# A change to a kernel

A Trainium2 kernel in Tile for eight cores. Each change is traced through the code before it is run; then its result is given, and at the end why.

## The inputs

From the reference program:

~~~python
D_MODEL = 1024
BATCH = 1
SEQ = 256
DEPTH = 2
N_MIXERS = 2
N_CONV_LAYERS = (DEPTH + 1) // 2
N_ATTN_LAYERS = DEPTH // 2
N_HEADS = 16
HEAD_DIM = D_MODEL // N_HEADS
MOBA_BLOCK = 256
MOBA_TOP_K = 3
Q_CHUNK = 64
CONV_WIDTH = 31
D_FF = 4 * D_MODEL
N_MOD = 6
EPS = 1e-6
kernel_name = "hybrid_conv_moba_adaln_trunk"
_drawn_inputs = setup_float32
def setup_float32(seed: int = 0) -> dict:
    key = jax.random.key(0)
    ks = iter(jax.random.split(key, 32))
    nrm = lambda shape, s: jax.random.normal(next(ks), shape, jnp.float32) * s
    D = D_MODEL
    return {
        "x": nrm((BATCH, SEQ, D), 1.0),
        "c": nrm((BATCH, D), 1.0),
        "ada_w": nrm((DEPTH, D, N_MOD * D), 0.5 * D ** -0.5),
        "ada_b": nrm((DEPTH, N_MOD * D), 0.02),
        "mix_norm_g": 1.0 + nrm((DEPTH, D), 0.1),
        "mlp_norm_g": 1.0 + nrm((DEPTH, D), 0.1),
        "conv_w_in": nrm((N_CONV_LAYERS, D, 2 * D), D ** -0.5),
        "conv_b_in": nrm((N_CONV_LAYERS, 2 * D), 0.02),
        "conv_dw": nrm((N_CONV_LAYERS, CONV_WIDTH, D), CONV_WIDTH ** -0.5),
        "conv_dw_b": nrm((N_CONV_LAYERS, D), 0.02),
        "conv_ln_g": 1.0 + nrm((N_CONV_LAYERS, D), 0.1),
        "conv_ln_b": nrm((N_CONV_LAYERS, D), 0.02),
        "conv_w_out": nrm((N_CONV_LAYERS, D, D), D ** -0.5),
        "conv_b_out": nrm((N_CONV_LAYERS, D), 0.02),
        "attn_w_qkv": nrm((N_ATTN_LAYERS, D, 3 * D), D ** -0.5),
        "attn_q_norm_g": 1.0 + nrm((N_ATTN_LAYERS, HEAD_DIM), 0.1),
        "attn_k_norm_g": 1.0 + nrm((N_ATTN_LAYERS, HEAD_DIM), 0.1),
        "attn_w_o": nrm((N_ATTN_LAYERS, D, D), D ** -0.5),
        "mlp_w1": nrm((DEPTH, D, D_FF), D ** -0.5),
        "mlp_w2": nrm((DEPTH, D_FF, D), D_FF ** -0.5),
    }
def setup_float32(seed=0):
    import zlib
    import numpy as np
    out = dict(_drawn_inputs(seed))
    spreads = {}
    factors = {'conv_b_in': 8.0,
     'conv_dw_b': 7.632,
     'conv_ln_b': 8.0,
     'conv_b_out': 8.0,
     'attn_q_norm_g': 8.0,
     'attn_k_norm_g': 6.435}
    for name, (base, spread) in spreads.items():
        noise = np.random.default_rng([zlib.crc32(name.encode()), seed]).standard_normal(out[name].shape)
        drawn = base * np.exp(spread * noise) if base else spread * noise
        out[name] = __import__('jax').numpy.asarray(drawn.astype(out[name].dtype))
    for name, factor in factors.items():
        out[name] = (out[name] * factor).astype(out[name].dtype)
    return out
def setup_inputs():
    return {k: jnp.asarray(v).astype(jnp.bfloat16) for k, v in setup_float32(0).items()}
~~~

## The kernel

This version passes the check below. Lines that stand in the diff are not repeated here, as marked.

~~~python
import numpy as np
import ml_dtypes
import concourse.bass as bass
from concourse import mybir
from concourse.masks import make_identity
BF = mybir.dt.bfloat16
F32 = mybir.dt.float32
ALL = ("core_a", "core_b", "hbm")
A = mybir.ActivationFunctionType
OP = mybir.AluOpType
AX = mybir.AxisListType
ET = mybir.EngineType
G8 = [list(range(8))]
EPS = 1e-6
def input_shard_spec():
    return {
        "c": (None, ALL),
        "ada_w": (None, ALL, None),
        "conv_dw": (None, None, ALL),
        "conv_dw_b": (None, ALL),
        "mlp_w1": (None, None, ALL),
        "mlp_w2": (None, ALL, None),
    }
def _alibi_rows():
    slopes = (2.0 ** (-8.0 * np.arange(1, 17) / 16)).astype(np.float32)
    full = slopes[:, None] * np.arange(256, dtype=np.float32)[None, :]
    parts, rest = [], full.copy()
    for _ in range(3):
        h = rest.astype(ml_dtypes.bfloat16)
        parts.append(h)
        rest = rest - h.astype(np.float32)
    rows = np.stack(parts, 0)
    return np.concatenate([rows[:, :, 0:128], rows], axis=2).reshape(3, 16 * 384)
def kernel(tc, ins, outs):
    nc = tc.nc
    P = 128
    with tc.sbuf_pool(name="sb", bufs=1) as sb, tc.psum_pool(name="psp", bufs=1) as psp:
        with tc.manual_schedule(engines={ET.SP, ET.PE, ET.DVE, ET.Activation, ET.Pool}):
            _emit(tc, nc, ins, outs, sb, psp, P)
def _emit(tc, nc, ins, outs, sb, psp, P):
    V, S, T, G = nc.vector, nc.scalar, nc.tensor, nc.gpsimd
    def tile(shape, dt, name, tag=None):
        return sb.tile(shape, dt, name=name, tag=tag or name)
    cnt = [0]
    def psum(shape, dt, tag):
        cnt[0] += 1
        return psp.tile(shape, dt, tag=tag, name=f"{tag}_{cnt[0]}")
    def exchange(pieces):
        with tc.collective(replica_groups=G8, shared_outs=[d for d, _, _, _ in pieces], sems=len(pieces)) as cc:
            incs = []
            for i, (d, s_, p, kind) in enumerate(pieces):
                incs.append(cc.remote_dma_broadcast_einops(d, s_, remote_sem=cc.sems[i], **{kind: p}))
            for i, (d, _, _, _) in enumerate(pieces):
                cc.wait_inc(cc.sems[i], incs[i], acquire=[d])
    def gate(loads, ev):
        for ld in loads:
# ... lines 57 to 87 stand in the diff
    G.dma_start(out=vb[8:16, :], in_=kp("conv_ln_b"))
    G.dma_start(out=vb[16:24, :], in_=kp("conv_b_out"))
    G.dma_start(out=vb[24:40, :], in_=kp("mlp_norm_g"))
    for i, nme in enumerate(("attn_q_norm_g", "attn_k_norm_g")):
        G.dma_start(out=vb[40 + i:41 + i, :].rearrange("o (h d) -> o h d", h=2), in_=ins[nme][:].unsqueeze(1).to_broadcast([1, 2, 64]))
    cmask = tile([P, P], BF, "cmask")
    G.memset(cmask[:], 0.0)
    G.affine_select(out=cmask[:], in_=cmask[:], compare_op=OP.is_ge, fill=-1e30, base=0,
                    pattern=[[-1, P]], channel_multiplier=1)
    plus8 = tile([P, 96], F32, "plus8")
    V.memset(plus8[:], 0.0)
    for c0 in (8, 32, 56, 80):
        V.memset(plus8[:, c0:c0 + 8], 0.125)
    ones = tile([P, 256], BF, "ones")
    V.memset(ones[:], 1.0)
    onesm = tile([P, P], BF, "onesm")
    V.memset(onesm[:], 1.0 / 1024)
    bones = tile([P, P], BF, "bones")
    V.memset(bones[:], 0.0)
    V.memset(bones[0:64, 0:64], 1.0 / 64)
    V.memset(bones[64:128, 64:128], 1.0 / 64)
    epst = tile([P, 1], F32, "epst")
    V.memset(epst[:], EPS)
    upad = tile([P, 286], BF, "upad")
    V.memset(upad[:, 0:30], 0.0)
    ones3 = tile([3, P], BF, "ones3")
    V.memset(ones3[:], 1.0)
    identf = tile([P, P], F32, "identf")
    V.tensor_copy(out=identf[:], in_=ident[:])
    pw = psum([P, 512], F32, "pW")
    def warm(n):
        for _ in range(n):
            T.matmul(pw[:, 0:256], lhsT=ident[:], rhs=ones[:], start=True, stop=True)
# ... lines 121 to 126 stand in the diff
    table(LNEXP)
    pva = psum([P, 1024], BF, "pA")
    T.transpose(pva[:, 0:112], va[:], ident[0:112, 0:112])
    vac = tile([P, 112], F32, "vac")
    V.tensor_copy(out=vac[:], in_=pva[:, 0:112])
    ab8 = tile([P, 96], F32, "ab8")
    V.scalar_tensor_tensor(out=ab8[:], in0=vac[:, 0:96], scalar=0.125, in1=plus8[:], op0=OP.mult, op1=OP.add)
    mixg = lambda l: vac[:, 96 + l * 8:104 + l * 8]
    pvd = psum([P, 1024], BF, "pB")
    T.transpose(pvd[:, 0:32], vd[:], ident[0:32, 0:32])
    dwc = tile([P, 32], BF, "dwc")
# ... lines 138 to 169 stand in the diff
    kb = tile([3, 768], BF, "kb")
    alibi_d = nc.inline_tensor(_alibi_rows(), name="alibi_rows")
    nc.sync.dma_start(out=kb[:], in_=alibi_d[:, bass.ds(pid * 768, 768)])
# ... lines 173 to 180 stand in the diff
            T.transpose(ptx[k // 4][:, k % 4, t * P:(t + 1) * P], xt[:, t, k * P:(k + 1) * P], ident[:])
    sq = tile([P, 3, 1024], BF, "sqx")
    ssx = tile([P, 3], F32, "ssx")
    rsx = tile([P, 2], F32, "rsx")
    S.activation(out=sq[:, 0, :], in_=xt[:, 0, :], func=A.Square, accum_out=ssx[:, 0:1])
    V.scalar_tensor_tensor(out=sq[:, 1, 0:512], in0=xt[:, 1, 512:1024], scalar=1.0, in1=xt[:, 1, 512:1024], op0=OP.mult, op1=OP.mult, accum_out=ssx[:, 2:3])
    S.activation(out=sq[:, 2, 0:512], in_=xt[:, 1, 0:512], func=A.Square, accum_out=ssx[:, 1:2])
    mods_sum("a")
    amul0 = tile([P, 8], F32, "amul0")
    V.tensor_tensor(out=amul0[:], in0=mod(0, 1), in1=mixg(0), op=OP.mult)
    shb0 = tile([P, 8], BF, "shb0")
    V.tensor_copy(out=shb0[:], in_=mod(0, 0))
    h0 = tile([P, 8, 256], BF, "h0")
    def evac0(k, eng):
        pt = ptx[k // 4][:, k % 4, :]
        if eng is V:
            V.tensor_scalar(out=h0[:, k, :], in0=pt, scalar1=amul0[:, k:k + 1], scalar2=None, op0=OP.mult)
        else:
            S.activation(out=h0[:, k, :], in_=pt, func=A.Copy, scale=amul0[:, k:k + 1])
# ... lines 200 to 210 stand in the diff
    for h in (1, 0):
        if h == 0:
            pg = psum([P, 512], F32, "pF")
            for k in range(8):
                T.matmul(pg[:, 0:256], lhsT=wci[:, k, 1, :], rhs=h0[:, k, :], start=k == 0, stop=k == 7)
            prs = psum([P, 512], F32, "pC")
            for t in range(2):
                T.matmul(prs[:, t * P:(t + 1) * P], lhsT=rsx[:, t:t + 1].to_broadcast([P, P]), rhs=identf[:], start=True, stop=True)
        for k in range(8):
            T.matmul(pcs[:, h:h + 1], lhsT=wci[:, k, h, :], rhs=shb0[:, k:k + 1], start=k == 0, stop=k == 7)
    bi = tile([P, 2], F32, "bi")
    V.tensor_copy(out=bi[:], in_=pvi[:, 0:2])
    cin = tile([P, 2], F32, "cin")
    V.tensor_tensor(out=cin[:, 1:2], in0=pcs[:, 1:2], in1=bi[:, 1:2], op=OP.add)
    rsb0 = tile([P, 256], F32, "rsb0")
    S.copy(out=rsb0[:], in_=prs[:, 0:256])
    pa = psum([P, 512], F32, "pG")
    for k in range(8):
        T.matmul(pa[:, 0:256], lhsT=wci[:, k, 0, :], rhs=h0[:, k, :], start=k == 0, stop=k == 7)
    gs = tile([P, 256], F32, "gs")
    V.tensor_tensor(out=gs[:], in0=pg[:, 0:256], in1=rsb0[:], op=OP.mult)
    sg = tile([P, 256], F32, "sg")
# ... lines 233 to 253 stand in the diff
    V.tensor_copy(out=vbc[:], in_=pvb[:, 0:42])
    lng, lnb, bout = vbc[:, 0:8], vbc[:, 8:16], vbc[:, 16:24]
    mlpg = lambda l: vbc[:, 24 + l * 8:32 + l * 8]
    pxo = psum([P, 8, 32], BF, "pB")
    for k in range(8):
        T.transpose(pxo[:, k, :], xo[:, k * P:(k + 1) * P], ident[0:32, 0:32])
    xres = tile([P, 8, 32], F32, "xres")
# ... lines 261 to 280 stand in the diff
    V.tensor_tensor(out=var[:], in0=psq[:, 0:32], in1=msq[:], op=OP.subtract)
    V.tensor_scalar(out=var[:], in0=var[:], scalar1=0.0, scalar2=None, op0=OP.max)
# ... lines 283 to 290 stand in the diff
    V.tensor_tensor(out=z[:], in0=z[:], in1=cb(lnb), op=OP.add)
    vv = tile([P, 8, 32], BF, "vv")
    S.activation(out=vv[:], in_=z[:], func=A.Silu)
    table(LNEXP)
    def proj_norm(w, rhs, xb, g1, amul, nm, exch):
        g1A = tile([P, 8], F32, "g1A" + nm)
        V.tensor_tensor(out=g1A[:], in0=g1, in1=amul, op=OP.mult)
        xbA = tile([P, 8, 32], F32, "xbA" + nm)
        V.tensor_tensor(out=xbA[:], in0=xb[:], in1=cb(amul), op=OP.mult)
        py = [psum([P, 4, 32], F32, t) for t in ("pG", "pF")]
        xr = tile([P, 8, 32], F32, "x" + nm)
        xa = tile([P, 8, 32], BF, "xa" + nm)
        tmp = tile([P, 8, 32], F32, "tm" + nm)
        for i in range(2):
            for m in range(4 * i, 4 * i + 4):
                for k in range(8):
                    T.matmul(py[i][:, m % 4, :], lhsT=w[:, k, m * P:(m + 1) * P], rhs=rhs[:, k, :], start=k == 0, stop=k == 7)
        for i in range(2):
            s = slice(4 * i, 4 * i + 4)
            V.tensor_tensor(out=tmp[:, s, :], in0=py[i][:], in1=cb(g1A[:, s], 4), op=OP.mult)
            ev = V.tensor_tensor(out=xa[:, s, :], in0=tmp[:, s, :], in1=xbA[:, s, :], op=OP.add)
        for i in range(2):
# ... lines 313 to 319 stand in the diff
        for i in range(2):
            S.activation(out=s2[:, 4 * i:4 * i + 4, :], in_=xr[:, 4 * i:4 * i + 4, :], func=A.Square)
        ps = psum([P, 512], F32, "pE")
# ... lines 323 to 335 stand in the diff
        pr_ = psum([P, 512], F32, tag)
        for m in range(n):
            for k in range(8):
                T.matmul(pr_[:, m:m + 1], lhsT=w(k, m), rhs=shb[:, k:k + 1], start=k == 0, stop=k == 7)
        col = tile([P, n], F32, "col" + nm)
        V.tensor_copy(out=col[:], in_=pr_[:, 0:n])
        return col
    PIECES = ((0, 4), (4, 6), (6, 8))
    def mlp(l, hg, rsb, col, nm, before_out, during):
        hid = tile([P, 4, 256], BF, "hid" + nm)
        pms = [psum([P, 2, 256], F32, t) for t in ("pA", "pB")]
        for kh in range(2):
            for m in range(4):
# ... lines 349 to 360 stand in the diff
        po = [psum([P, 2, 256], F32, t) for t in ("pC", "pD", "pE", "pF")]
        slot = lambda m: po[m % 4][:, m // 4, :]
        def evac(m):
            i = [i for i, (a, b) in enumerate(PIECES) if a <= m < b][0]
            src = slot(m).rearrange("p (s t) -> p s t", s=8)
            dst = hp[i][:, :, m - PIECES[i][0], :]
            if m == 7:
                V.tensor_scalar(out=dst[:, 0:4, :], in0=src[:, 0:4, :], scalar1=g2[:, m:m + 1], scalar2=None, op0=OP.mult)
                return S.activation(out=dst[:, 4:8, :], in_=src[:, 4:8, :], func=A.Copy, scale=g2[:, m:m + 1])
            if m % 2 == 0:
                return S.activation(out=dst, in_=src, func=A.Copy, scale=g2[:, m:m + 1])
            return V.tensor_scalar(out=dst, in0=src, scalar1=g2[:, m:m + 1], scalar2=None, op0=OP.mult)
        for k in range(4):
            for m in range(4):
                T.matmul(slot(m), lhsT=w2[l][:, k, m * P:(m + 1) * P], rhs=hid[:, k, :], start=k == 0, stop=k == 3)
        for m in range(4):
            evac(m)
        for m in range(4, 8):
            for k in range(4):
# ... lines 380 to 391 stand in the diff
    V.tensor_tensor(out=amul1[:], in0=mod(0, 4), in1=mlpg(0), op=OP.mult)
    gb = tile([P, 8], F32, "gb")
    V.tensor_tensor(out=gb[:], in0=mod(0, 2), in1=bout, op=OP.mult)
    xb = tile([P, 8, 32], F32, "xb")
    V.tensor_tensor(out=xb[:], in0=xres[:], in1=cb(gb[:]), op=OP.add)
    cols = {}
    def during1():
        cols[1] = shift_cols(mod(0, 3), lambda k, m: w1[0][:, k, m * P:(m + 1) * P], 4, "1", "pC")
        warm(6)
    x1, hg1, rsb1, ev = proj_norm(wout, vv, xb, mod(0, 2), amul1[:], "1", during1)
    wqkv = tile([P, 8, 3, P], BF, "wqkv")
    def load_qkv(h):
        return nc.sync.dma_start(out=wqkv[:, :, h, :], in_=ins["attn_w_qkv"][0, :, bass.ds(pid * 128 + h * 1024, 128)].rearrange("(k p) n -> p k n", p=P))
# ... lines 405 to 510 stand in the diff
    def during4():
        cols[3] = shift_cols(mod(1, 3), lambda k, m: w1[1][:, k, m * P:(m + 1) * P], 4, "3", "pC")
        warm(6)
# ... lines 514 to 530 stand in the diff
~~~

## The check

Each version is built for the chip and then run in the instruction-level simulator with its race detector on. The run must end, and the outputs must be finite and agree with the reference within bounds. A version can fail by a data race, a semaphore race, a deadlock, NaN or inf, wrong values, a read of memory that it has not written, or a refusal by the build. The simulator fills memory that was never written with NaN and refuses most reads of bytes that still belong to an earlier tile. Tile gives a tile its slot at its first write; tiles of one tag take their slots in the order in which the code first writes them, while other ready work may be reordered; a deadlock over slots is found when the kernel is built. The race detector takes semaphore waits and drains, with what follows from them, as order. Queue order serves between TensorE's matmuls and transposes, except in the row-tile case below; on another engine it does not order a compute instruction's write after an earlier compute instruction's read, whatever the distance. It also counts as data races, when nothing orders them, two engines on one PSUM bank and 32-partition quadrant, reads included; two matmuls from different row tiles of one tiling mode into one bank and quadrant; and two Pool instructions in which different Q7 cores both read or both write the same 16 partitions, the cores being counted from each operand's start partition. A wait on an engine's compute instruction covers its earlier compute instructions. Most reads of SBUF or PSUM bytes last written under another tensor's name are refused, padding included.

## Change 1, to the kernel above

~~~diff
--- before.py
+++ after.py
@@ -57,31 +57,31 @@
             tc.add_manual_dep(ld.ins, ev.ins.name, mybir.DependencyInfo(mybir.DependencyClass.Sync, mybir.DependencyReason.DATA), reason="pace loads")
     table = S.preload_act_table_set
     SILU, LNEXP, SIGM = "silu_and_others", "natural_log_exp_and_others", "sigmoid_and_others"
-    ct = tile([P, 1], BF, "ct")
-    nc.sync.dma_start(out=ct[:], in_=ins["c"][0].rearrange("(p o) -> p o", o=1))
     adaw = tile([P, 2, 6144], BF, "adaw")
     def load_ada(l, j0, j1):
         return nc.sync.dma_start(out=adaw[:, l, j0 * P:j1 * P], in_=ins["ada_w"][l, :, j0 * P:j1 * P])
     load_ada(0, 0, 16)
+    ct = tile([P, 1], BF, "ct")
+    S.dma_start(out=ct[:], in_=ins["c"][0].rearrange("(p o) -> p o", o=1))
     va = tile([112, P], BF, "va")
-    S.dma_start(out=va[0:96, :], in_=ins["ada_b"][:].rearrange("l (k p) -> (l k) p", p=P))
-    S.dma_start(out=va[96:112, :], in_=ins["mix_norm_g"][:].rearrange("l (k p) -> (l k) p", p=P))
+    nc.sync.dma_start(out=va[0:96, :], in_=ins["ada_b"][:].rearrange("l (k p) -> (l k) p", p=P))
     vd = tile([32, P], BF, "vd")
     S.dma_start(out=vd[0:31, :], in_=ins["conv_dw"][0])
+    S.dma_start(out=vd[31:32, :], in_=ins["conv_dw_b"][:])
+    S.dma_start(out=va[96:112, :], in_=ins["mix_norm_g"][:].rearrange("l (k p) -> (l k) p", p=P))
     xt = tile([P, 2, 1024], BF, "xt")
     for t in range(2):
         nc.sync.dma_start(out=xt[:, t, :], in_=ins["x"][0, t * P:(t + 1) * P, :])
     pid = nc.sync.partition_id()
-    vi = tile([2, P], BF, "vi")
-    nc.sync.dma_start(out=vi[:], in_=ins["conv_b_in"][0].rearrange("(h c) -> h c", h=2)[:, bass.ds(pid * 128, 128)])
     wci = tile([P, 8, 2, P], BF, "wci")
     def load_ci(q, h):
         src = ins["conv_w_in"][0].rearrange("(k p) (h n) -> p k h n", p=P, h=2)
         return nc.sync.dma_start(out=wci[:, 4 * q:4 * q + 4, h, :], in_=src[:, 4 * q:4 * q + 4, h, bass.ds(pid * 128, 128)])
     load_ci(0, 1)
+    vi = tile([2, P], BF, "vi")
+    nc.sync.dma_start(out=vi[:], in_=ins["conv_b_in"][0].rearrange("(h c) -> h c", h=2)[:, bass.ds(pid * 128, 128)])
     ident = tile([P, P], BF, "ident")
     make_identity(nc, ident[:])
-    G.dma_start(out=vd[31:32, :], in_=ins["conv_dw_b"][:])
     vb = tile([48, P], BF, "vb")
     kp = lambda nme: ins[nme][:].rearrange("l (k p) -> (l k) p", p=P)
     G.dma_start(out=vb[0:8, :], in_=kp("conv_ln_g"))
@@ -121,6 +121,7 @@
     def rsqrt(out, in_):
         S.activation(out=out, in_=in_, func=A.Ln, bias=epst[0:in_.shape[0], :])
         return S.activation(out=out, in_=out, func=A.Exp, scale=-0.5)
+    warm(12)
     table(SILU)
     cond = tile([P, 1], BF, "cond")
     S.activation(out=cond[:], in_=ct[:], func=A.Silu)
@@ -138,32 +139,34 @@
     V.tensor_copy(out=dwc[:], in_=pvd[:, 0:32])
     dwb = tile([P, 1], F32, "dwb")
     V.tensor_copy(out=dwb[:], in_=pvd[:, 31:32])
-    dg = tile([P, 31, P], BF, "dg")
+    dg = tile([P, 20, P], BF, "dg")
+    dg2 = tile([P, 11, P], BF, "dg2")
     def diag(j0, j1):
         V.tensor_tensor(out=dg[:, j0:j1, :], in0=ident[:].unsqueeze(1).to_broadcast([P, j1 - j0, P]),
                         in1=dwc[:, j0:j1].unsqueeze(2).to_broadcast([P, j1 - j0, P]), op=OP.mult)
     mods = tile([P, 96], F32, "mods")
     mod = lambda l, j: mods[:, l * 48 + j * 8:l * 48 + j * 8 + 8]
     mparts = {}
-    def gemv(name, l, j0, j1, tag):
-        n = j1 - j0
+    def gemv(name, cols, tag):
+        c0, c1 = cols
+        n = c1 - c0
         pm = psum([P, 512], F32, tag)
-        for j in range(n):
-            T.matmul(pm[:, j:j + 1], lhsT=adaw[:, l, (j0 + j) * P:(j0 + j + 1) * P], rhs=cond[:], start=True, stop=True)
-        c0 = l * 48 + j0
+        for i, c in enumerate(range(c0, c1)):
+            l, j = c // 48, c % 48
+            T.matmul(pm[:, i:i + 1], lhsT=adaw[:, l, j * P:(j + 1) * P], rhs=cond[:], start=True, stop=True)
         part = tile([P, n], F32, "mp" + name)
-        ev = V.tensor_tensor(out=part[:], in0=pm[:, 0:n], in1=ab8[:, c0:c0 + n], op=OP.add)
+        ev = V.tensor_tensor(out=part[:], in0=pm[:, 0:n], in1=ab8[:, c0:c1], op=OP.add)
         allp = tile([P, 8, n], F32, "ma" + name)
-        mparts[name] = (part, allp, c0, n)
-        exchange([(allp[:], part[:], "R p f -> S p R f", "repeat")])
-        return ev
+        mparts[name] = (allp, c0, n)
+        return (allp[:], part[:], "R p f -> S p R f", "repeat"), ev
     def mods_sum(name):
-        _, allp, c0, n = mparts[name]
+        allp, c0, n = mparts[name]
         V.tensor_reduce(out=mods[:, c0:c0 + n], in_=allp[:].rearrange("p r f -> p f r"), axis=AX.X, op=OP.add)
-    diag(0, 4)
-    ev = gemv("a", 0, 0, 16, "pC")
-    loads = [load_ci(1, 1), load_ci(0, 0), load_ci(1, 0)]
-    gate(loads[:1], ev)
+    diag(0, 2)
+    piece, ev = gemv("a", (0, 16), "pC")
+    exchange([piece])
+    lds = [load_ci(1, 1), load_ci(0, 0), load_ci(1, 0)]
+    gate(lds[:1], ev)
     load_ada(0, 16, 40)
     xo = tile([32, 1024], BF, "xo")
     nc.sync.dma_start(out=xo[:], in_=ins["x"][0, bass.ds(pid * 32, 32), :])
@@ -173,8 +176,10 @@
     wout = tile([P, 8, 1024], BF, "wout", "wo")
     def load_k(dst, src, q, n):
         return nc.sync.dma_start(out=dst[:, q * n:(q + 1) * n, :], in_=src.rearrange("(k p) n -> p k n", p=P)[:, q * n:(q + 1) * n, :])
-    for q in range(2):
-        load_k(wout, ins["conv_w_out"][0], q, 2)
+    for q in range(5):
+        load_k(wout, ins["conv_w_out"][0], q, 1)
+    G.tensor_tensor(out=dg2[:], in0=ident[:].unsqueeze(1).to_broadcast([P, 11, P]),
+                    in1=dwc[:, 20:31].unsqueeze(2).to_broadcast([P, 11, P]), op=OP.mult)
     ptx = [psum([P, 4, 256], BF, "pD"), psum([P, 4, 256], BF, "pE")]
     for t in range(2):
         for k in range(8):
@@ -200,11 +205,14 @@
     evac0(0, V)
     V.tensor_tensor(out=ssx[:, 1:2], in0=ssx[:, 1:2], in1=ssx[:, 2:3], op=OP.add)
     rl_ = tile([P, 2], F32, "rlx")
+    evac0(1, S)
+    evac0(3, S)
     S.activation(out=rl_[:], in_=ssx[:, 0:2], func=A.Ln, bias=epst[:], scale=1.0 / 1024)
     S.activation(out=rsx[:], in_=rl_[:], func=A.Exp, scale=-0.5)
     table(SIGM)
-    for k, e in ((1, V), (2, V), (3, V), (4, V), (5, S), (6, V), (7, S)):
-        evac0(k, e)
+    for k in (2, 4, 5, 6, 7):
+        evac0(k, V)
+    diag(2, 11)
     pvi = psum([P, 1024], BF, "pA")
     T.transpose(pvi[:, 0:2], vi[:], ident[0:2, 0:2])
     pcs = psum([P, 512], F32, "pB")
@@ -233,21 +241,27 @@
     S.activation(out=sg[:], in_=gs[:], func=A.Sigmoid, bias=cin[:, 1:2])
     table(LNEXP)
     V.tensor_tensor(out=cin[:, 0:1], in0=pcs[:, 0:1], in1=bi[:, 0:1], op=OP.add)
-    diag(4, 16)
     as_ = tile([P, 256], F32, "as_")
     V.tensor_tensor(out=as_[:], in0=pa[:, 0:256], in1=rsb0[:], op=OP.mult)
     V.scalar_tensor_tensor(out=upad[:, 30:286], in0=as_[:], scalar=cin[:, 0:1], in1=sg[:], op0=OP.add, op1=OP.mult)
-    diag(16, 31)
-    pc = psum([P, 512], F32, "pD")
-    for j in range(31):
-        T.matmul(pc[:, 0:256], lhsT=dg[:, j, :], rhs=upad[:, j:j + 256], start=j == 0, stop=j == 30)
+    diag(11, 20)
     u2 = tile([P, 256], BF, "u2")
     ut = tile([P, 8, 32], BF, "ut")
-    V.tensor_scalar(out=u2[:, 0:128], in0=pc[:, 0:128], scalar1=dwb[:], scalar2=None, op0=OP.add)
-    ev = S.activation(out=u2[:, 128:256], in_=pc[:, 128:256], func=A.Identity, bias=dwb[:])
-    exchange([(ut[:], u2[:].rearrange("p (s t) -> p s t", s=8), "R p S t -> S p R t", "rearrange")])
-    loads = [load_k(wout, ins["conv_w_out"][0], q, 2) for q in range(2, 4)]
-    gate(loads[:1], ev)
+    for hf in range(2):
+        t0 = 128 * hf
+        pc = psum([P, 512], F32, ("pD", "pE")[hf])
+        for j in range(31):
+            w = dg[:, j, :] if j < 20 else dg2[:, j - 20, :]
+            T.matmul(pc[:, 0:128], lhsT=w, rhs=upad[:, t0 + j:t0 + j + 128], start=j == 0, stop=j == 30)
+        if hf == 0:
+            V.tensor_scalar(out=u2[:, 0:128], in0=pc[:, 0:128], scalar1=dwb[:], scalar2=None, op0=OP.add)
+        else:
+            evu = S.activation(out=u2[:, 128:256], in_=pc[:, 0:128], func=A.Identity, bias=dwb[:])
+    piece, ev = gemv("b", (16, 40), "pC")
+    exchange([(ut[:], u2[:].rearrange("p (s t) -> p s t", s=8), "R p S t -> S p R t", "rearrange"), piece])
+    gate([load_k(wout, ins["conv_w_out"][0], 5, 1)], evu)
+    lds = [load_k(wout, ins["conv_w_out"][0], q, 1) for q in (6, 7)]
+    gate(lds[:1], ev)
     pvb = psum([P, 1024], BF, "pA")
     T.transpose(pvb[:, 0:42], vb[0:42, :], ident[0:42, 0:42])
     vbc = tile([P, 42], F32, "vbc")
@@ -261,20 +275,21 @@
     V.tensor_copy(out=xres[:], in_=pxo[:])
     qkg = tile([P, 1], F32, "qkg")
     V.scalar_tensor_tensor(out=qkg[:], in0=vbc[:, 40:41], scalar=0.125, in1=vbc[:, 41:42], op0=OP.mult, op1=OP.mult)
-    gemv("b", 0, 16, 40, "pC")
-    w1 = [tile([P, 8, 512], BF, f"w1_{l}", "w1") for l in range(2)]
-    w2 = [tile([P, 4, 1024], BF, f"w2_{l}", "w2") for l in range(2)]
+    w1 = [tile([P, 8, 512], BF, "w1_0", "w1")]
+    w2 = [tile([P, 4, 1024], BF, "w2_0", "w2")]
     [load_k(w1[0], ins["mlp_w1"][0], q, 4) for q in range(2)]
     bc = lambda ap, n=8: ap.unsqueeze(1).to_broadcast([P, n, 32])
     cb = lambda ap, n=8: ap.unsqueeze(2).to_broadcast([P, n, 32])
     usq = tile([P, 8, 32], BF, "usq")
     V.tensor_tensor(out=usq[:], in0=ut[:], in1=ut[:], op=OP.mult)
-    pmean = psum([P, 512], F32, "pE")
+    d = tile([P, 8, 32], F32, "d")
+    pmean = psum([P, 512], F32, "pG")
     for k in range(8):
         T.matmul(pmean[:, 0:32], lhsT=onesm[:], rhs=ut[:, k, :], start=k == 0, stop=k == 7)
     psq = psum([P, 512], F32, "pF")
     for k in range(8):
         T.matmul(psq[:, 0:32], lhsT=onesm[:], rhs=usq[:, k, :], start=k == 0, stop=k == 7)
+    V.tensor_tensor(out=d[:], in0=ut[:], in1=bc(pmean[:, 0:32]), op=OP.subtract)
     msq = tile([P, 32], F32, "msq")
     S.activation(out=msq[:], in_=pmean[:, 0:32], func=A.Square)
     var = tile([P, 32], F32, "var")
@@ -283,8 +298,6 @@
     rln = tile([P, 32], F32, "rln")
     rsqrt(rln[:], var[:])
     table(SILU)
-    d = tile([P, 8, 32], F32, "d")
-    V.tensor_tensor(out=d[:], in0=ut[:], in1=bc(pmean[:, 0:32]), op=OP.subtract)
     V.tensor_tensor(out=d[:], in0=d[:], in1=cb(lng), op=OP.mult)
     z = tile([P, 8, 32], F32, "z")
     V.tensor_tensor(out=z[:], in0=d[:], in1=bc(rln[:]), op=OP.mult)
@@ -313,7 +326,7 @@
             s = slice(4 * i, 4 * i + 4)
             V.tensor_tensor(out=xr[:, s, :], in0=py[i][:], in1=cb(g1[:, s], 4), op=OP.mult)
             V.tensor_tensor(out=xr[:, s, :], in0=xr[:, s, :], in1=xb[:, s, :], op=OP.add)
-        hg, rsb = stats_send(xr, xa, nm, exch)
+        hg, rsb, ev = stats_send(xr, xa, nm, exch)
         return xr, hg, rsb, ev
     def stats_send(xr, xa, nm, during):
         s2 = tile([P, 8, 32], BF, "s2" + nm)
@@ -323,13 +336,13 @@
         for k in range(8):
             T.matmul(ps[:, 0:32], lhsT=onesm[:], rhs=s2[:, k, :], start=k == 0, stop=k == 7)
         rr = tile([P, 32], F32, "rr" + nm)
-        rsqrt(rr[:], ps[:, 0:32])
+        ev = rsqrt(rr[:], ps[:, 0:32])
         hg = [tile([P, 4, 256], BF, f"hg{nm}{i}") for i in range(2)]
         rsb = tile([P, 256], F32, "rsb" + nm)
         exchange([(hg[i][:].rearrange("p k (r t) -> p k r t", r=8), xa[:, 4 * i:4 * i + 4, :], "R p k t -> S p k R t", "repeat") for i in range(2)]
                  + [(rsb[:].rearrange("p (r t) -> p r t", r=8), rr[:], "R p t -> S p R t", "repeat")])
         during()
-        return hg, rsb
+        return hg, rsb, ev
     def shift_cols(sh, w, n, nm, tag):
         shb = tile([P, 8], BF, "shb" + nm)
         V.tensor_copy(out=shb[:], in_=sh)
@@ -349,12 +362,19 @@
                 for k in range(4):
                     T.matmul(pms[m // 2][:, m % 2, :], lhsT=w1[l][:, kh * 4 + k, m * P:(m + 1) * P], rhs=hg[kh][:, k, :],
                              start=kh == 0 and k == 0 and m % 2 == 0, stop=kh == 1 and k == 3 and m % 2 == 1)
+        tt = [tile([P, 256], F32, f"tt{nm}{m}") for m in range(4)]
+        rl = [tile([P, 256], BF, f"rl{nm}{m}") for m in range(4)]
+        def sqr(m):
+            V.tensor_tensor(out=hid[:, m, :], in0=rl[m][:], in1=rl[m][:], op=OP.mult)
         for m in range(4):
-            tt = tile([P, 256], F32, f"tt{nm}{m}")
-            V.tensor_tensor(out=tt[:], in0=pms[m // 2][:, m % 2, :], in1=rsb[:], op=OP.mult)
-            rl = tile([P, 256], BF, f"rl{nm}{m}")
-            S.activation(out=rl[:], in_=tt[:], func=A.Relu, bias=col[:, m:m + 1])
-            V.tensor_tensor(out=hid[:, m, :], in0=rl[:], in1=rl[:], op=OP.mult)
+            V.tensor_tensor(out=tt[m][:], in0=pms[m // 2][:, m % 2, :], in1=rsb[:], op=OP.mult)
+            if m < 3:
+                S.activation(out=rl[m][:], in_=tt[m][:], func=A.Relu, bias=col[:, m:m + 1])
+            else:
+                V.tensor_scalar(out=rl[m][:], in0=tt[m][:], scalar1=col[:, m:m + 1], scalar2=0.0, op0=OP.add, op1=OP.max)
+            if m > 0:
+                sqr(m - 1)
+        sqr(3)
         before_out()
         g2 = mod(l, 5)
         hp = [tile([P, 8, b - a, 32], BF, f"hp{nm}{i}") for i, (a, b) in enumerate(PIECES)]
@@ -380,12 +400,12 @@
                 T.matmul(slot(m), lhsT=w2[l][:, k, m * P:(m + 1) * P], rhs=hid[:, k, :], start=k == 0, stop=k == 3)
             ev = evac(m)
         rp = [tile([P, 8, 32 * (b - a)], BF, f"rp{nm}{i}") for i, (a, b) in enumerate(PIECES)]
-        exchange([(rp[i][:], hp[i][:].rearrange("p s m t -> p s (m t)"), "R p S f -> S p R f", "rearrange") for i in range(3)])
-        during()
-        pr = psum([P, 8, 32], F32, "pG")
+        extra = during()
+        exchange([(rp[i][:], hp[i][:].rearrange("p s m t -> p s (m t)"), "R p S f -> S p R f", "rearrange") for i in range(3)] + extra)
+        pr = [psum([P, 4, 32], F32, t) for t in ("pG", "pA")]
         for i, (a, b) in enumerate(PIECES):
             for r in range(8):
-                T.matmul(pr[:, a:b, :].rearrange("p m t -> p (m t)"), lhsT=ident[:], rhs=rp[i][:, r, :], start=r == 0, stop=r == 7)
+                T.matmul(pr[a // 4][:, a % 4:a % 4 + b - a, :].rearrange("p m t -> p (m t)"), lhsT=ident[:], rhs=rp[i][:, r, :], start=r == 0, stop=r == 7)
         return pr, ev
     mods_sum("b")
     amul1 = tile([P, 8], F32, "amul1")
@@ -405,106 +425,122 @@
     lds = [load_k(w2[0], ins["mlp_w2"][0], 0, 2), load_ada(0, 40, 48), load_k(w2[0], ins["mlp_w2"][0], 1, 2), load_ada(1, 0, 16), load_qkv(0)]
     gate(lds[:1], ev)
     def before1():
-        gemv("e", 0, 40, 48, "pG")
+        piece, _ = gemv("e", (40, 48), "pG")
+        exchange([piece])
         mods_sum("e")
     def during2():
-        gemv("c", 1, 0, 16, "pA")
-        warm(4)
+        piece, _ = gemv("c", (48, 64), "pB")
+        warm(3)
+        return [piece]
     pr, ev = mlp(0, hg1, rsb1, cols[1], "1", before1, during2)
+    mods_sum("c")
+    amul2 = tile([P, 8], F32, "amul2")
+    V.tensor_tensor(out=amul2[:], in0=mod(1, 1), in1=mixg(1), op=OP.mult)
     x2 = tile([P, 8, 32], F32, "x2")
     xa2 = tile([P, 8, 32], BF, "xa2")
-    V.tensor_tensor(out=xa2[:], in0=pr[:], in1=x1[:], op=OP.add)
-    ev2 = V.tensor_tensor(out=x2[:], in0=pr[:], in1=x1[:], op=OP.add)
+    for i in range(2):
+        s_ = slice(4 * i, 4 * i + 4)
+        V.tensor_tensor(out=x2[:, s_, :], in0=pr[i][:], in1=x1[:, s_, :], op=OP.add)
+        V.tensor_tensor(out=xa2[:, s_, :], in0=x2[:, s_, :], in1=cb(amul2[:, s_], 4), op=OP.mult)
     lds = [load_qkv(1), load_qkv(2)]
     gate(lds[:1], ev)
-    wqs = tile([P, 8, 3, P], BF, "wqs")
     psc = []
     def during3():
-        mods_sum("c")
-        amul2 = tile([P, 8], F32, "amul2")
-        V.tensor_tensor(out=amul2[:], in0=mod(1, 1), in1=mixg(1), op=OP.mult)
-        for h in range(3):
-            if h == 2:
-                cols["q"] = shift_cols(mod(1, 0), lambda k, m: wqkv[:, k, m, :], 3, "2", "pD")
-            for k in range(8):
-                V.tensor_scalar(out=wqs[:, k, h, :], in0=wqkv[:, k, h, :], scalar1=amul2[:, k:k + 1], scalar2=None, op0=OP.mult)
         psc.extend([psum([P, 512], F32, "pF"), psum([P, 512], F32, "pG")])
         for i in range(2):
-            T.matmul(psc[i][:, 0:384], lhsT=ones3[:], rhs=kb[:, i * 384:(i + 1) * 384], start=True, stop=False)
-            for c0, nk in ((0, 128), (128, 256)):
-                T.matmul(psc[i][:, c0 + nk - 128:c0 + nk], lhsT=ident[:], rhs=cmask[:], start=False, stop=False)
-    hg2, rsb2 = stats_send(x2, xa2, "2", during3)
+            T.matmul(psc[i][:, 0:256], lhsT=ones3[:], rhs=kb[:, i * 384 + 128:(i + 1) * 384], start=True, stop=False)
+            T.matmul(psc[i][:, 128:256], lhsT=ident[:], rhs=cmask[:], start=False, stop=False)
+        warm(6)
+        cols["q"] = shift_cols(mod(1, 0), lambda k, m: wqkv[:, k, m, :], 3, "2", "pD")
+    hg2, rsb2, ev2 = stats_send(x2, xa2, "2", during3)
     wo = tile([P, 8, 1024], BF, "wo", "wo")
-    lds = [load_ada(1, 16, 48)] + [load_k(wo, ins["attn_w_o"][0], q, 2) for q in range(4)]
+    lds = [load_ada(1, 16, 48)] + [load_k(wo, ins["attn_w_o"][0], q, 2) for q in range(2)]
     gate(lds[:1], ev2)
     colq = cols["q"]
-    cqg = tile([P, 1], F32, "cqg")
     pqk = [psum([P, 512], F32, t) for t in ("pA", "pB", "pC")]
-    for h in range(3):
-        for kh in range(2):
-            for k in range(4):
-                T.matmul(pqk[h][:, 0:256], lhsT=wqs[:, kh * 4 + k, h, :], rhs=hg2[kh][:, k, :], start=kh == 0 and k == 0, stop=kh == 1 and k == 3)
+    def qkv_mm(h, kh):
+        for k in range(4):
+            T.matmul(pqk[h][:, 0:256], lhsT=wqkv[:, kh * 4 + k, h, :], rhs=hg2[kh][:, k, :], start=kh == 0 and k == 0, stop=kh == 1 and k == 3)
     tq = [tile([P, 256], F32, f"tq{h}") for h in range(3)]
+    sqk = [tile([P, 256], BF, f"sqk{h}") for h in range(2)]
     qk = [tile([P, 256], BF, f"qk{h}") for h in range(2)]
     rqk = [tile([P, 256], F32, f"rqk{h}") for h in range(2)]
     tqg = tile([P, 256], F32, "tqg")
+    pss = [psum([P, 512], F32, t) for t in ("pD", "pE")]
     for h in range(2):
+        for kh in range(2):
+            qkv_mm(h, kh)
         V.tensor_tensor(out=tq[h][:], in0=pqk[h][:, 0:256], in1=rsb2[:], op=OP.mult)
-        sqk = tile([P, 256], BF, f"sqk{h}")
-        S.activation(out=sqk[:], in_=tq[h][:], func=A.Square, bias=colq[:, h:h + 1])
-        pss = psum([P, 512], F32, ("pD", "pE")[h])
-        T.matmul(pss[:, 0:256], lhsT=bones[:], rhs=sqk[:], start=True, stop=True)
-        rsqrt(rqk[h][:], pss[:, 0:256])
+        S.activation(out=sqk[h][:], in_=tq[h][:], func=A.Square, bias=colq[:, h:h + 1])
+    qkv_mm(2, 0)
+    T.matmul(pss[0][:, 0:256], lhsT=bones[:], rhs=sqk[0][:], start=True, stop=True)
+    T.matmul(pss[1][:, 0:256], lhsT=bones[:], rhs=sqk[1][:], start=True, stop=True)
+    qkv_mm(2, 1)
+    piece, evd = gemv("d", (64, 96), "pA")
+    exchange([piece])
+    lds = [load_k(wo, ins["attn_w_o"][0], q, 2) for q in range(2, 4)]
+    gate(lds[:1], evd)
+    for h in range(2):
+        rsqrt(rqk[h][:], pss[h][:, 0:256])
     V.tensor_scalar(out=tqg[:], in0=tq[0][:], scalar1=colq[:, 0:1], scalar2=qkg[:], op0=OP.add, op1=OP.mult)
+    V.tensor_tensor(out=qk[0][:], in0=tqg[:], in1=rqk[0][:], op=OP.mult)
     V.tensor_tensor(out=tq[2][:], in0=pqk[2][:, 0:256], in1=rsb2[:], op=OP.mult)
-    V.tensor_tensor(out=qk[0][:], in0=tqg[:], in1=rqk[0][:], op=OP.mult)
     V.scalar_tensor_tensor(out=qk[1][:], in0=tq[1][:], scalar=colq[:, 1:2], in1=rqk[1][:], op0=OP.add, op1=OP.mult)
     vch = tile([P, 256], BF, "vch")
     S.activation(out=vch[:], in_=tq[2][:], func=A.Identity, bias=colq[:, 2:3])
-    for i in range(2):
-        b = slice(64 * i, 64 * i + 64)
-        for c0, nk in ((128, 256), (0, 128)):
-            T.matmul(psc[i][:, c0:c0 + nk], lhsT=qk[0][b, c0:c0 + 128], rhs=qk[1][b, 0:nk], start=False, stop=c0 == 0)
-    pvt = psum([P, 1024], BF, "pA")
+    pss0 = psum([P, 2, P], F32, "pA")
+    for i in range(2):
+        T.matmul(pss0[:, i, :], lhsT=ones3[:], rhs=kb[:, i * 384:i * 384 + 128], start=i == 0, stop=False)
+        T.matmul(pss0[:, i, :], lhsT=ident[:], rhs=cmask[:], start=False, stop=False)
+    hd = lambda i: slice(64 * i, 64 * i + 64)
+    for i in range(2):
+        T.matmul(psc[i][:, 0:256], lhsT=qk[0][hd(i), 128:256], rhs=qk[1][hd(i), :], start=False, stop=True)
+    for i in range(2):
+        T.matmul(pss0[:, i, :], lhsT=qk[0][hd(i), 0:128], rhs=qk[1][hd(i), 0:128], start=False, stop=i == 1)
+    pvt = psum([P, 1024], BF, "pC")
     for t in range(2):
         T.transpose(pvt[:, t * P:(t + 1) * P], vch[:, t * P:(t + 1) * P], ident[:])
     vt = tile([P, 256], BF, "vt")
-    nmx = tile([P, 4], F32, "nmx")
-    sm = tile([P, 4], F32, "sm")
-    rsm = tile([P, 4], F32, "rsm")
-    pb = tile([P, 2, 384], BF, "pb")
-    pbn = tile([P, 2, 384], BF, "pbn")
-    ptt = tile([P, 2, 384], BF, "ptt")
-    work = [(0, 128, 384), (1, 128, 384), (0, 0, 128), (1, 0, 128)]
-    for j, (i, c0, c1) in enumerate(work):
-        V.tensor_reduce(out=nmx[:, j:j + 1], in_=psc[i][:, c0:c1], axis=AX.X, op=OP.max, negate=True)
-        S.activation(out=pb[:, i, c0:c1], in_=psc[i][:, c0:c1], func=A.Exp, bias=nmx[:, j:j + 1], accum_out=sm[:, j:j + 1])
+    nmx = [tile([P, 2], F32, f"nmx{i}") for i in range(2)]
+    sm = [tile([P, 1], F32, f"sm{j}") for j in range(4)]
+    rsm = [tile([P, 1], F32, f"rsm{j}") for j in range(4)]
+    work = [(0, 256), (1, 256), (0, 128), (1, 128)]
+    pb = [tile([P, n], BF, f"pb{j}") for j, (_, n) in enumerate(work)]
+    pbn = [tile([P, n], BF, f"pbn{j}") for j, (_, n) in enumerate(work)]
+    ptt = [tile([P, n], BF, f"ptt{j}") for j, (_, n) in enumerate(work)]
+    scores = [psc[0][:, 0:256], psc[1][:, 0:256], pss0[:, 0, :], pss0[:, 1, :]]
+    for i in range(2):
+        V.tensor_reduce(out=nmx[0][:, i:i + 1], in_=scores[i], axis=AX.X, op=OP.max, negate=True)
+    V.tensor_reduce(out=nmx[1][:], in_=pss0[:], axis=AX.X, op=OP.max, negate=True)
+    for j in range(4):
+        S.activation(out=pb[j][:], in_=scores[j], func=A.Exp, bias=nmx[j // 2][:, j % 2:j % 2 + 1], accum_out=sm[j][:])
     S.copy(out=vt[:], in_=pvt[:, 0:256])
-    pt = [psum([P, 1024], BF, t) for t in ("pD", "pE")]
-    for j, (i, c0, c1) in enumerate(work):
-        V.reciprocal(out=rsm[:, j:j + 1], in_=sm[:, j:j + 1])
-        V.tensor_scalar(out=pbn[:, i, c0:c1], in0=pb[:, i, c0:c1], scalar1=rsm[:, j:j + 1], scalar2=None, op0=OP.mult)
-        for b0 in range(c0, c1, P):
-            T.transpose(pt[i][:, b0:b0 + P], pbn[:, i, b0:b0 + P], ident[:])
-    po = psum([P, 512], F32, "pB")
-    for j, (i, c0, c1) in enumerate(work):
-        (S.copy if i == 0 else V.tensor_copy)(out=ptt[:, i, c0:c1], in_=pt[i][:, c0:c1])
-    for j, (i, c0, c1) in enumerate(work):
-        b = slice(64 * i, 64 * i + 64)
-        vs = lambda t: vt[:, t * 128 + 64 * i:t * 128 + 64 * i + 64]
-        if c0 == 128:
-            T.matmul(po[b, 128:256], lhsT=vs(0), rhs=ptt[:, i, 128:256], start=True, stop=False)
-            T.matmul(po[b, 128:256], lhsT=vs(1), rhs=ptt[:, i, 256:384], start=False, stop=True)
-        else:
-            T.matmul(po[b, 0:128], lhsT=vs(0), rhs=ptt[:, i, 0:128], start=True, stop=True)
+    pt = [psum([P, 1024], BF, t) for t in ("pD", "pE", "pF", "pG")]
+    for j, (i, n) in enumerate(work):
+        V.reciprocal(out=rsm[j][:], in_=sm[j][:])
+        V.tensor_scalar(out=pbn[j][:], in0=pb[j][:], scalar1=rsm[j][:], scalar2=None, op0=OP.mult)
+        for b0 in range(0, n, P):
+            T.transpose(pt[j][:, b0:b0 + P], pbn[j][:, b0:b0 + P], ident[:])
+    S.copy(out=ptt[0][:], in_=pt[0][:, 0:256])
+    S.copy(out=ptt[1][:], in_=pt[1][:, 0:256])
+    V.tensor_copy(out=ptt[2][:], in_=pt[2][:, 0:128])
+    V.tensor_copy(out=ptt[3][:], in_=pt[3][:, 0:128])
+    vs = lambda t, i: vt[:, t * 128 + 64 * i:t * 128 + 64 * i + 64]
+    po = [psum([P, 512], F32, t) for t in ("pB", "pA")]
+    for i in range(2):
+        T.matmul(po[0][hd(i), 0:128], lhsT=vs(0, i), rhs=ptt[i][:, 0:128], start=True, stop=False)
+        T.matmul(po[0][hd(i), 0:128], lhsT=vs(1, i), rhs=ptt[i][:, 128:256], start=False, stop=True)
+    for i in range(2):
+        T.matmul(po[1][hd(i), 0:128], lhsT=vs(0, i), rhs=ptt[2 + i][:], start=True, stop=True)
     ob = tile([P, 256], BF, "ob")
-    V.tensor_copy(out=ob[:, 128:256], in_=po[:, 128:256])
-    ev = S.copy(out=ob[:, 0:128], in_=po[:, 0:128])
+    S.copy(out=ob[:, 128:256], in_=po[0][:, 0:128])
+    ev = V.tensor_copy(out=ob[:, 0:128], in_=po[1][:, 0:128])
     ot = tile([P, 8, 32], BF, "ot")
     exchange([(ot[:], ob[:].rearrange("p (s t) -> p s t", s=8), "R p S t -> S p R t", "rearrange")])
+    w1.append(tile([P, 8, 512], BF, "w1_1", "w1"))
+    w2.append(tile([P, 4, 1024], BF, "w2_1", "w2"))
     lds = [load_k(w1[1], ins["mlp_w1"][1], q, 4) for q in range(2)]
     gate(lds[:1], ev)
-    gemv("d", 1, 16, 48, "pA")
     mods_sum("d")
     amul3 = tile([P, 8], F32, "amul3")
     V.tensor_tensor(out=amul3[:], in0=mod(1, 4), in1=mlpg(1), op=OP.mult)
@@ -514,17 +550,22 @@
     x3, hg3, rsb3, ev = proj_norm(wo, ot, x2, mod(1, 2), amul3[:], "3", during4)
     lds = [load_k(w2[1], ins["mlp_w2"][1], q, 2) for q in range(2)]
     gate(lds[:1], ev)
-    pr, ev = mlp(1, hg3, rsb3, cols[3], "3", lambda: None, lambda: warm(4))
+    def during5():
+        warm(3)
+        return []
+    pr, ev = mlp(1, hg3, rsb3, cols[3], "3", lambda: None, during5)
     x4 = tile([P, 8, 32], BF, "x4")
-    V.tensor_tensor(out=x4[:], in0=pr[:], in1=x3[:], op=OP.add)
-    pf = psum([P, 2, P], BF, "pA")
-    for k in range(8):
-        g, j = k // 2, k % 2
-        T.transpose(pf[32 * g:32 * g + 32, j, :], x4[:, k, :], ident[:], tile_position=(0, 32 * g))
-    fo = tile([P, 256], BF, "fo")
-    V.tensor_copy(out=fo[:], in_=pf[:].rearrange("p j c -> p (j c)"))
-    fin = tile([P, 8, 256], BF, "fin")
-    exchange([(fin[:], fo[:], "R p f -> S p R f", "repeat")])
+    fo = tile([P, 2, P], BF, "fo")
+    fin = [tile([P, 8, 256], BF, f"fin{i}") for i in range(2)]
     ov = outs[0][0].rearrange("(r t) (g f) -> g t r f", t=32, g=4)
+    for i in range(2):
+        s_ = slice(4 * i, 4 * i + 4)
+        V.tensor_tensor(out=x4[:, s_, :], in0=pr[i][:], in1=x3[:, s_, :], op=OP.add)
+        pf = psum([P, 2, P], BF, ("pB", "pC")[i])
+        for k in range(4 * i, 4 * i + 4):
+            g, j = k // 2, k % 2
+            T.transpose(pf[32 * g:32 * g + 32, j, :], x4[:, k, :], ident[:], tile_position=(0, 32 * g))
+        V.tensor_copy(out=fo[64 * i:64 * i + 64], in_=pf[64 * i:64 * i + 64])
+    exchange([(fin[i][64 * i:64 * i + 64], fo[64 * i:64 * i + 64].rearrange("p j c -> p (j c)"), "R p f -> S p R f", "repeat") for i in range(2)])
     for g in range(4):
-        (nc.sync if g % 2 == 0 else nc.scalar).dma_start(out=ov[g], in_=fin[32 * g:32 * g + 32])
+        (nc.sync if g % 2 == 0 else nc.scalar).dma_start(out=ov[g], in_=fin[g // 2][32 * g:32 * g + 32])
~~~

### Trace

1. Hunks in the diff's order.
 - Loads: `ct`, `va`, `vd` and `vi` move between queues. `warm(12)` is added before `table(SILU)`.
 - `dg` becomes 20 blocks plus `dg2` with 11, built on Pool. `gemv` takes a column range and returns a piece. `wout` loads are split by one k.
 - `evac0` and `diag` are reordered. The convolution becomes two halves in tags pD and pE. Piece b joins the `ut` exchange.
 - `pmean` moves from pE to pG and `d` is computed earlier. `stats_send` also returns `ev`.
 - `mlp` gets per-m `tt`/`rl` lists and `pr` as two banks, pG and pA. Piece c rides the partial-sum exchange, tag pB.
 - Layer 2: `amul2` scales `xa2` and `wqs` is dropped. `psc` shrinks to 256 columns, and a new `pss0` `[P, 2, P]` F32 in pA holds the first query half of both heads.
 - Softmax tiles are split per j; `pt` takes four banks and `po` two. The final transposes go in halves into pB and pC, with `fin` as two tiles.

2. Loads. Does `vd` row 31 still get written? `S.dma_start(out=vd[31:32, :], in_=ins["conv_dw_b"][:])` writes it, and `va[0:96]` plus `va[96:112]` cover all 112 rows that `T.transpose(pva[:, 0:112], va[:], ...)` reads. `vi` is written before its transpose. `warm(12)` reads `ident` and `ones`, both written earlier. These close.

3. `dg2` on Pool: SBUF operands only (`ident`, `dwc`, `dg2`), all from partition 0, so each core keeps its own 16 partitions. Blocks: `diag(0, 2)`, `diag(2, 11)`, `diag(11, 20)` give 0..19; `dg2` gives 20..30. At j=0 the weight is `dg[:, 0]`, at j=20 it is `dg2[:, 0]`, at j=30 it is `dg2[:, 10]`. The right half reads `upad` columns 128..285 of 286, so it is in bounds.

4. Convolution banks: `pc` for hf=0 takes pD and for hf=1 pE, after the `ptx` tiles, whose last readers are the `evac0` calls. Each half has its own bank and a full start/stop group. V reads one and S the other, so no shared bank arises.

5. `gemv` arithmetic: `(16, 40)` gives n=24 and l=0; `(48, 64)` gives l=1, j=0..15; `(64, 96)` gives l=1, j=16..47. These match the old ranges, and `ab8[:, c0:c1]` has the same width. `mods_sum("b")`, "e", "c" and "d" each follow the exchange carrying their piece: for c, `during()` runs first and `exchange(... + extra)` then sends it, with one semaphore per piece.

6. `pr` pieces: (0,4) goes to `pr[0]` slots 0..3; (4,6) to `pr[1]` slots 0..1; (6,8) to `pr[1]` slots 2..3. The third group's start clears bits in the pA bank, but the second group has already finished its r=7. The values survive, because the clear touches bits only. Tag pA was held by `pms[0]`, read before then, and pB is free for piece c likewise.

7. Layer 2 algebra: `xa2 = x2 * amul2` goes out as `hg2`, and `wqkv` is used unscaled, so the product is the old one. The statistics use `xr = x2`, unscaled. `shift_cols(mod(1, 0), ...)` uses raw `wqkv` as before.

8. Scores, second query half: `psc[0]` in pF and `psc[1]` in pG. For i=0, `lhsT=qk[0][hd(0), 128:256]` sits on partitions 0..63; for i=1 on 64..127. Those are two row tiles with K=64, but they write different banks. That closes by the two tags.

9. Scores, first query half. `pss0 = psum([P, 2, P], F32, "pA")` is 2*128*4 = 1024 bytes per partition, so both heads lie in one 2 KiB bank. Bits first: i=0's ones matmul starts and clears the bank; i=1's has start=False, finds clear bits and overwrites. The masks then add. Values would be right so far, and these matmuls use K=3 and K=128.

10. Then `T.matmul(pss0[:, i, :], lhsT=qk[0][hd(i), 0:128], rhs=qk[1][hd(i), 0:128], start=False, stop=i == 1)`. Trip i=0: lhsT and rhs on partitions 0..63, row tile 0, output all 128 partitions, columns 0..127 of the pA bank. Trip i=1: partitions 64..127, row tile 64, output all 128 partitions, columns 128..255 of the same bank. Both have K=64 and 128 output partitions, hence one tiling mode. All four quadrants coincide.

11. Does anything order the pair? They are consecutive on TensorE with nothing between them. The second needs no result of the first: its columns are disjoint, and both wait on the same `qk` writers. Queue order would be the only edge. The Trainium skill's PSUM page states that two TensorE writes from different row tiles of one tiling mode into one bank and quadrant collide, and that software must synchronize them. Disjoint columns do not help, since the collision is by bank and quadrant. The printed check names this case as a data race as well. No printed line adds a wait.

12. Remaining places. `po[0][hd(i), ...]` uses K=128 with outputs at partitions 0 and 64: column tiles, not row tiles. `pt[2]` and `pt[3]` in pF and pG follow the exps reading `psc`. `po[1]` in pA follows the exps reading `pss0`. `nmx[1]` reduces `[P, 2, 128]` to `[P, 2]`. `pvt` in pC follows the read of `pqk[2]`.

13. Slots and space: `w1_1` and `w2_1` are created after mlp 0, and their loads come once the first tiles' readers are issued. `wqs` (6 KiB per partition) goes away, while the second `fin` adds 4 KiB and the small tiles little, so space does not grow. Final halves: `fo` partitions 0..63 come from g=0,1 and 64..127 from g=2,3, and each `fin[i]` is read only in the half it received.

14. Weighing: builds, shapes, slots and algebra close on the printed lines. The pair in `pss0` stands on every schedule, because the two matmuls are adjacent with no wait. The forecast is a data race at the first-half score matmuls, reported as a PSUM bank conflict between two row tiles.

Verdict before the run: it fails with a data race (chance of passing: 5 in 100).

### Result

The version failed with a data race.

~~~text
concourse.bass_interp.WorkerRaceCondition: Worker process crashed during simulation: 1 (exit code 1), 2 (exit code 1), 3 (exit code 1), 4 (exit code 1), 5 (exit code 1), 6 (exit code 1), 7 (exit code 1)
Worker 1 raised bass_rust.PsumBankConflict: PSUM bank conflict (core 0): PE WRITE(pA_43_1021) and the earlier PE WRITE(pA_43_1021) both use PSUM bank 1, partitions 0-31, and nothing orders them: the earlier instruction is PE instruction #1046 and engine PE is only synchronized with PE instructions through #1032. PSUM collision: two Tensor Engine matmuls from different row tiles (stationary operands at SBUF partitions 0 and 64, tiling mode 64x128) write the same PSUM bank quadrant (partitions 0-127 and 0-127) without ordering. The PE array runs different row tiles of one tiling mode concurrentl [cut]
Prior Instruction I-1028 :  PE Matmult out=[dt.float32@pA_43_1021_set:[[256, 128], [1, 128]]] in=[dt.bfloat16@qk1_933_set:[[256, 64], [1, 128]], dt.bfloat16@qk0_932_set:[[256, 64], [1, 128]]] start_tensor_calc=False stop_tensor_calc=False tile_size=(64, 128) tile_position=(0, 0) ldweights=False  layer=timed_kernel
Current Instruction I-1029 :  PE Matmult out=[dt.float32@pA_43_1021_set+128:[[256, 128], [1, 128]]] in=[dt.bfloat16@qk1_933_set+16384:[[256, 64], [1, 128]], dt.bfloat16@qk0_932_set+16384:[[256, 64], [1, 128]]] start_tensor_calc=False stop_tensor_calc=True tile_size=(64, 128) tile_position=(64, 0) ldweights=False  update:S[PE_88]+=2 layer=timed_kernel
Prior Instruction Traceback:
File "kernel.py", line 39, in kernel
_emit(tc, nc, ins, outs, sb, psp, P)
File "kernel.py", line 499, in _emit
T.matmul(pss0[:, i, :], lhsT=qk[0][hd(i), 0:128], rhs=qk[1][hd(i), 0:128], start=False, stop=i == 1)
~~~

## Trying a fix

Steps 10 and 11 found it: I-1028 and I-1029 are the two `qk` trips into `pss0` (`pA_43_1021`, bank 1), row tiles 0 and 64, mode 64x128, PE ordered only through #1032. Each head needs its own bank; pB is free after `tq[1]` until `po[0]`.

~~~diff
--- before.py
+++ after.py
@@ -489,13 +489,13 @@
     vch = tile([P, 256], BF, "vch")
     S.activation(out=vch[:], in_=tq[2][:], func=A.Identity, bias=colq[:, 2:3])
-    pss0 = psum([P, 2, P], F32, "pA")
-    for i in range(2):
-        T.matmul(pss0[:, i, :], lhsT=ones3[:], rhs=kb[:, i * 384:i * 384 + 128], start=i == 0, stop=False)
-        T.matmul(pss0[:, i, :], lhsT=ident[:], rhs=cmask[:], start=False, stop=False)
+    pss0 = [psum([P, 512], F32, t) for t in ("pA", "pB")]
+    for i in range(2):
+        T.matmul(pss0[i][:, 0:128], lhsT=ones3[:], rhs=kb[:, i * 384:i * 384 + 128], start=True, stop=False)
+        T.matmul(pss0[i][:, 0:128], lhsT=ident[:], rhs=cmask[:], start=False, stop=False)
     hd = lambda i: slice(64 * i, 64 * i + 64)
     for i in range(2):
         T.matmul(psc[i][:, 0:256], lhsT=qk[0][hd(i), 128:256], rhs=qk[1][hd(i), :], start=False, stop=True)
     for i in range(2):
-        T.matmul(pss0[:, i, :], lhsT=qk[0][hd(i), 0:128], rhs=qk[1][hd(i), 0:128], start=False, stop=i == 1)
+        T.matmul(pss0[i][:, 0:128], lhsT=qk[0][hd(i), 0:128], rhs=qk[1][hd(i), 0:128], start=False, stop=True)
     pvt = psum([P, 1024], BF, "pC")
     for t in range(2):
@@ -509,8 +509,7 @@
     pbn = [tile([P, n], BF, f"pbn{j}") for j, (_, n) in enumerate(work)]
     ptt = [tile([P, n], BF, f"ptt{j}") for j, (_, n) in enumerate(work)]
-    scores = [psc[0][:, 0:256], psc[1][:, 0:256], pss0[:, 0, :], pss0[:, 1, :]]
-    for i in range(2):
-        V.tensor_reduce(out=nmx[0][:, i:i + 1], in_=scores[i], axis=AX.X, op=OP.max, negate=True)
-    V.tensor_reduce(out=nmx[1][:], in_=pss0[:], axis=AX.X, op=OP.max, negate=True)
+    scores = [psc[0][:, 0:256], psc[1][:, 0:256], pss0[0][:, 0:128], pss0[1][:, 0:128]]
+    for j in range(4):
+        V.tensor_reduce(out=nmx[j // 2][:, j % 2:j % 2 + 1], in_=scores[j], axis=AX.X, op=OP.max, negate=True)
     for j in range(4):
         S.activation(out=pb[j][:], in_=scores[j], func=A.Exp, bias=nmx[j // 2][:, j % 2:j % 2 + 1], accum_out=sm[j][:])
~~~

The 64-row matmuls of the first query half now write pA and pB, as those of `psc` write pF and pG, so no two row tiles share a bank. Each bank gets its own start and stop. pB passes from `pqk[1]` to `pss0[1]` and, after the exp for j=3, to `po[0]`, in program order on all queues, so no slot cycle arises. No eighth tag beyond pW is added. The remaining risk is a fault in later code that the crash hid. Chance of passing: 88 in 100.

The patched version passed the check.

The run confirms that giving each head its own bank ends the conflict, and that the crash hid no later fault that the check finds. It ran in the simulator, not on a chip. The patch cures the fault and gives up only the shared bank and the single reduction over both heads. The forecast's "so no two row tiles share a bank" is too wide: in pB, `ones3[:]` starts at partition 0 and head 1's `qk` slices at 64. The conflict concerns row tiles of one tiling mode.

## Why change 1 failed

The deciding rule is in the message and in the Trainium skill's PSUM page: different row tiles of one tiling mode may not write one bank and quadrant unordered, and queue order does not serve.

Before the change `psc[i]` held both query halves of head i, so each bank received `qk` matmuls from one row tile only.

The fault is one on the chip too: the PSUM page measured error 1004 at four or more fp32 columns, and these matmuls have 128. This kernel on a chip: not run.

The trace in hindsight. The forecast before the first run was right, and by the right cause. Steps 9 to 11 decided it.

Step 1 is false where it says "`ct`, `va`, `vd` and `vi` move between queues": `vi` is loaded by `nc.sync.dma_start` before and after, and only its place behind `load_ci(0, 1)` changes. Nothing rested on this.

The patched version changes only the lines of `pss0`, `scores` and the reductions, so its pass in the simulator agrees with what steps 2 to 8 and 13 conclude about the rest.

To carry over. When a change packs the outputs of per-head matmuls into one PSUM tile, check whether their operands start at different partitions (0 and 64 here): row tiles of one tiling mode need separate banks, separate 32-partition quadrants, or a wait or an explicit drain between them, however disjoint their columns.
